# A change to a kernel

A Trainium2 kernel in Tile. Each change is traced through the code before it is run; then its result is given, and at the end why.

## The inputs

From the reference program:

~~~python
D_MODEL = 1024
BATCH = 1
SEQ = 2048
DEPTH = 1
DEC_BATCH = 1
DEC_SEQ = 32
PAST_LEN = 2048
CHUNK = 64
D_MIX = D_MODEL
N_HEADS_ATTN = 8
HEAD_DIM = 64
D_ATTN = N_HEADS_ATTN * HEAD_DIM
D_CONV = D_MIX - D_ATTN
CONV_WIDTH = 3
D_FF = 2816
FFN_CONV_WIDTH = 3
Q_BLOCK = 128
ALPHA = (2 * DEPTH) ** 0.25
BETA = (8 * DEPTH) ** -0.25
LN_EPS = 1e-5
D_IN = 3 * D_ATTN + N_HEADS_ATTN + 3 * D_CONV
SPLITS = [D_ATTN, 2 * D_ATTN, 3 * D_ATTN, 3 * D_ATTN + N_HEADS_ATTN,
          3 * D_ATTN + N_HEADS_ATTN + D_CONV, 3 * D_ATTN + N_HEADS_ATTN + 2 * D_CONV]
kernel_name = "fox_shortconv_convffn_deepnorm_stream_step"
_first_inputs = setup_inputs
_narrow_inputs = setup_inputs
~~~

The reference program's inputs, by name, type and shape:

~~~text
x_prompt: float32 [1, 2048, 1024]
x_sample: float32 [1, 32, 1024]
cache_k: float32 [1, 1, 2048, 8, 64]
cache_v: float32 [1, 1, 2048, 8, 64]
cache_logf: float32 [1, 1, 2048, 8]
state_mix_conv: float32 [1, 1, 2, 512]
state_ffn_conv: float32 [1, 1, 2, 2816]
w_in: float32 [1, 1024, 3080]
b_f: float32 [1, 8]
conv_w: float32 [1, 3, 512]
conv_b: float32 [1, 512]
w_out: float32 [1, 1024, 1024]
ln1_g: float32 [1, 1024]
ln1_b: float32 [1, 1024]
w_up: float32 [1, 1024, 5632]
ffn_conv_w: float32 [1, 3, 2816]
ffn_conv_b: float32 [1, 2816]
w_down: float32 [1, 2816, 1024]
ln2_g: float32 [1, 1024]
ln2_b: float32 [1, 1024]
~~~

## The kernel

This version passes the check below. Parts that the changes do not touch are left out, as marked.

~~~python
from contextlib import ExitStack
import concourse.bass as bass
import concourse.tile as tile
from concourse import mybir
from concourse._compat import with_exitstack
F32 = mybir.dt.float32
F32R = mybir.dt.float32r
BF16 = mybir.dt.bfloat16
AF = mybir.ActivationFunctionType
ALU = mybir.AluOpType
AX = mybir.AxisListType
PSUM = bass.MemoryType.PSUM
DRAM = bass.MemoryType.DRAM
T = 2048
TS = 32
DM = 1024
KD = 8
H = 8
NG = 4
# ... lines 20 to 25 stand in the diff
    return GT + TS if j == 0 else GT
def wide(g):
    return 528 if g == 0 else 512
class Stores:
    def __init__(self, dma):
        self.dma = dma
        self.waiting = []
    def __call__(self, out, in_):
        self.waiting.append((out, in_))
# ... lines 35 to 38 left out
    def take(self, other):
        self.waiting += other.waiting
        other.waiting = []
class Kernel:
# ... lines 43 to 48 left out
    def dma(self, out, in_, eng=None):
        plain = lambda a: a.bitcast(F32) if a.dtype == F32R else a
        (eng or self.nc.sync).dma_start(plain(out), plain(in_))
    def hi(self, out, in_, eng):
# ... lines 53 to 55 left out
        elif eng == "act":
            nc.scalar.copy(out, in_)
        else:
            nc.vector.tensor_copy(out, in_)
    def lo(self, out, in_, hi):
        self.nc.vector.tensor_tensor(out=out, in0=in_, in1=hi.bitcast(F32), op=ALU.subtract)
    def three(self, out, sh, sl, mh, ml, start, stop, **kw):
        mm = self.nc.tensor.matmul
        mm(out, sh, mh, start=start, stop=False, **kw)
        mm(out, sh, ml, start=False, stop=False, **kw)
        mm(out, sl, mh, start=False, stop=stop, **kw)
# ... lines 67 to 90 left out
    def scratch(self, dp):
        t = lambda n, s, d=F32: dp.tile(s, d, name=n)
        self.KS = [t(f"ks{c}", [H, 132, GT]) for c in range(NG)]
        self.VS = [[t(f"vs{c}_{q}", [4, 128, 4, 128]) for q in range(2)] for c in range(NG)]
        self.QH = [t(f"qh{c}", [512, width(c)]) for c in range(NG)]
        self.QL = [t(f"ql{c}", [512, width(c)]) for c in range(NG)]
        self.KSs = [t(f"kss{c}", [H, 132, GT if c < 4 else TS]) for c in range(5)]
        self.VSn = [t(f"vsn{q}", [TS, 4, 128]) for q in range(2)]
        self.MX = [t(f"mx{j}", [4, 128, KD, 128], F32) for j in range(NG)]
        self.MXs = t("mxs", [128, KD, TS], F32)
        self.AX = [t(f"ax{n}", [128, DM], F32) for n in range(16)]
# ... lines 102 to 108 stand in the diff
        for k in range(KD):
            if wide and k >= 2:
                if k % 3 == 2:
                    big = wide.tile([128, 2176], F32, tag="p", bufs=5, name="xw")
                r = big[:, n * ((k + 1) % 3):n * ((k + 1) % 3) + n]
# ... lines 114 to 119 left out
            self.lo(b, r, a)
            self.x.append((a, b))
    def pieces(self, wp):
# ... lines 123 to 125 left out
        self.order = (m(2, 0) + [v0] + m(3, 1) + [v1] + m(4, 5, 8)) * NG + m(6, 7, 9) * NG
        self.wp = wp
        for t, n, b in (("wr", 1056, 2), ("wh", 1152, 3), ("wl", 1152, 3), ("pad", 112, 1)):
            wp.tile([128, n], F32 if t in ("wr", "pad") else F32R, tag=t, bufs=b, name="at" + t)
# ... lines 130 to 132 left out
    def fetch(self, upto):
        wp = self.wp
        for s in range(len(self.halves), min(upto, 2 * len(self.order))):
            src, w = self.order[s // 2]
            cuts = [slice(0, 4)] if s else [slice(0, 1), slice(1, 2), slice(2, 4)]
            r = wp.tile([128, 4, 264], F32, tag="wr", bufs=2, name="wr")[:, :, :w]
            a, b = (wp.tile([128, 1152], F32R, tag=t, bufs=3, name=t)[:, :4 * w].rearrange("p (k c) -> p k c", k=4)
                    for t in ("wh", "wl"))
# ... lines 141 to 150 left out
    def ahead(self):
# ... lines 152 to 154 left out
    def fetch_out(self, upto, tiles=None):
# ... lines 156 to 160 left out
                a, b = (self.wp.tile([128, 1152], F32R, tag=t, bufs=3, name=t)[:, :DM] for t in ("wh", "wl"))
# ... lines 162 to 165 left out
    def product(self, j, w, half, acc):
        sl = slice(128 * half, 128 * half + 128)
        out = []
        for c0, c1 in ([(0, GT)] if j else [(0, 272), (272, 544)]):
            ps = acc()[:, :c1 - c0]
            for k in range(KD):
                (wh, wl), (xh, xl) = w[k], self.x[k]
                self.three(ps, wh[:, sl], wl[:, sl], xh[:, c0:c1], xl[:, c0:c1], k == 0, k == KD - 1)
                if k % 2 and k < KD - 1:
                    yield 1.3 * (c1 - c0) / GT
            out.append((ps, slice(c0, c1)))
        return out
    def outputs(self, banks):
        out = []
        for ps, c in banks:
# ... lines 181 to 186 left out
    def qkv(self, j, pools, acc):
# ... lines 188 to 190 left out
        st = self.stores
# ... lines 192 to 290 left out
        for s in range(6):
            w = self.weights()
            half, what = divmod(s, 3)
            if what < 2:
                for e in range(2):
                    banks = yield from self.product(j, w, e, acc)
# ... lines 297 to 310 left out
    def conv(self, j, half, pools, acc):
# ... lines 312 to 316 left out
        ys = []
        st = self.stores
        for e in range(2):
# ... lines 320 to 327 left out
            banks = yield from self.product(j, w, 0, acc)
# ... lines 329 to 332 left out
            banks = yield from self.product(j, w, 1, acc)
# ... lines 334 to 341 left out
            wd = GT if j else GT + TS + 2
# ... lines 343 to 350 left out
        for e in range(2):
            i, y = 2 * half + e, ys[e]
            st.flush()
            banks = yield from self.product(j, w, e, acc)
# ... lines 355 to 363 left out
        rows, nt = lf.shape[:2]
# ... lines 365 to 368 left out
    def sums(self, ps, s, shift):
        rows, _, nt = s.shape[:3]
        n = ps.shape[1]
        order = [(0, 0)] + [(x, t) for t in range(1, nt) for x in range(2)] + [(1, 0)]
        for m, (x, t) in enumerate(order):
            self.nc.tensor.matmul(ps[:, 128 * t:], s[:, x, t, :], self.tri[:rows, shift:shift + n - 128 * t],
                                  start=(m == 0), stop=(m == len(order) - 1))
    def rows(self, ev, st, c, dst, n):
        a = ev.tile([8, GT + TS], F32R, tag="kh", bufs=2, name="ch")[:, :n]
        b = ev.tile([8, GT + TS], F32R, tag="kl", bufs=2, name="cl")[:, :n]
        self.hi(a, c, "dve")
        self.lo(b, c, a)
        st(dst[:, 128], a)
        st(dst[:, 130], b)
# ... lines 383 to 388 left out
        st = Stores(self.dma)
# ... lines 390 to 407 left out
        st = Stores(self.dma)
# ... lines 409 to 443 left out
        nc.scalar.activation(p, p, AF.Exp, bias=neg, accum_out=tot)
        nc.vector.reciprocal(r, tot)
        nc.gpsimd.tensor_scalar(p, p, r, 1.0, op0=ALU.mult, op1=ALU.mult)
    def attend(self, j, at, mmp, ptp, op):
        nc = self.nc
        st = Stores(self.dma)
        def load(h, j=j):
            q1 = at.tile([128, GT], F32R, tag="q1", bufs=2, name="q1")
            q2 = self.q2[h % 2]
            r = slice(64 * h, 64 * h + 64)
            self.dma(q1, self.QH[j][r, :GT].unsqueeze(1).to_broadcast([64, 2, GT]))
            self.dma(q2[0:64], self.QL[j][r, :GT])
            k1, k2 = [], []
            for c in range(j + 1):
                a = at.tile([128, GT], F32R, tag="k1", bufs=5, name="k1")
                b = at.tile([66, GT], F32R, tag="k2", bufs=5, name="k2")
                self.dma(a, self.KS[c][h, 0:128])
                self.dma(b, self.KS[c][h, 0:132:2])
                k1.append(a)
                k2.append(b)
            return q1, q2, k1, k2
# ... lines 465 to 471 left out
        def scores(h, i, ins):
            q1, q2, k1, k2 = ins
            qs = slice(128 * i, 128 * i + 128)
# ... lines 475 to 478 left out
                s = mmp.tile([128, GT], F32, tag="mm", name=f"s{j}s")[:, :w]
# ... lines 480 to 485 left out
        def values(h, pair, ps, vv):
# ... lines 487 to 489 left out
            def transposed(m):
                last = m == nk // 2 - 1
# ... lines 492 to 507 left out
            for m in range(nk // 2):
                last = m == nk // 2 - 1
# ... lines 510 to 512 left out
                order = [(0, ph), (1, ph), (1, pl), (0, pl)]
                for s, (x, pp) in enumerate(order):
                    kt = 2 * m + x
                    part = last and x == 1
                    oo = o[:, 128:256] if part else o
                    cs = slice(256, 384) if part else slice(256 * x, 256 * x + 256)
# ... lines 519 to 521 left out
            t0 = at.tile([128, 256], F32, tag="ot", bufs=2, name="ot")[:64]
# ... lines 523 to 531 left out
        todo = None
        for h in range(H):
            for pair in range(2):
# ... lines 535 to 545 left out
                todo = values(h, pair, ps, vv)
        yield from todo
        self.stores.take(st)
    def attend_sample(self, qs, ev, at, mmp, ptp):
        nc = self.nc
        self.stores.flush()
        for q in qs:
# ... lines 553 to 556 left out
            for e in range(4):
                bs = slice(32 * e, 32 * e + 32)
# ... lines 559 to 566 left out
                s = mmp.tile([128, GT], F32, tag="mm", name="ss")[:, :w]
# ... lines 568 to 580 left out
            o = mmp.tile([128, 4, 128], F32, tag="mm", name="osm")
            for c in range(5):
# ... lines 583 to 592 left out
                self.lo(pl[:rows, :w], pt[:rows, :w], ph[:rows, :w])
                for b in range(nb):
                    v = ev.tile([128, 4, 128], F32R, tag="vs", bufs=2, name="vvs")[:rows]
                    if c < 4:
# ... lines 597 to 601 left out
                        self.lo(v[:, :, 64:128], f, v[:, :, 0:64])
                    else:
                        self.dma(v, self.VSn[q])
                    bs = slice(128 * b, 128 * b + 128)
                    nc.tensor.matmul(o, ph[:rows, bs], v, start=(c == 0 and b == 0), stop=False)
                    nc.tensor.matmul(o, pl[:rows, bs], v, start=False, stop=(c == 4))
                yield 4
            t0 = at.tile([128, 256], F32, tag="ot", bufs=2, name="ots")[:, :128]
            for e in range(4):
                es = slice(32 * e, 32 * e + 32)
                nc.scalar.copy(t0[es], o[es, e, :])
            t1 = at.tile([128, 256], F32, tag="os", bufs=2, name="oss")[:, :64]
            nc.vector.tensor_tensor(out=t1, in0=t0[:, 0:64], in1=t0[:, 64:128], op=ALU.add)
            pt = ptp.tile([64, 128], F32, tag="pt", name="ptx")
            nc.tensor.transpose(pt, t1, self.ident)
            t2 = at.tile([128, 256], F32, tag="ot", bufs=2, name="ox")[:64, :128]
# ... lines 618 to 632 stand in the diff
        nc.vector.tensor_scalar(v, mv[:, 1:2], EPS, None, op0=ALU.add)
        nc.scalar.sqrt(s, v)
        nc.vector.scalar_tensor_tensor(out=y, in0=y, scalar=mv[:, 0:1], in1=g[:rows], op0=ALU.subtract, op1=ALU.mult)
        nc.vector.reciprocal(r, s)
        nc.vector.tensor_scalar(e, r, r, v, op0=ALU.mult, op1=ALU.mult)
        nc.vector.tensor_scalar(e, e, -0.5, 1.5, op0=ALU.mult, op1=ALU.add)
        nc.vector.tensor_scalar(r, r, e, None, op0=ALU.mult)
        nc.vector.scalar_tensor_tensor(out=out, in0=y, scalar=r, in1=b[:rows], op0=ALU.mult, op1=ALU.add)
    def row(self, n):
        return self.rp.tile([128, 1060], F32, tag="row", bufs=6, name="row")[:, :n]
    def bank(self, pp):
        return pp.tile([128, 2, GT], F32, tag="b", bufs=4, name="b")
    def turn(self, item, ps, st):
        t, x1, rows = item
        pts = []
        for half in range(2):
            pt = ps().rearrange("p (k c) -> p k c", k=4)[:, :, :rows]
            for k in range(4):
                c = GT * half + 128 * k
                self.nc.tensor.transpose(pt[:, k, :], x1[:, c:c + 128], self.ident[:rows, :rows])
            pts.append(pt)
        xt = self.row(DM).rearrange("p (k c) -> p k c", k=KD)[:, :, :rows]
        for half, pt in enumerate(pts):
            self.nc.scalar.copy(xt[:, 4 * half:4 * half + 4], pt)
# ... lines 657 to 659 left out
        elif t < 8:
# ... lines 661 to 668 left out
    def mix(self, ra, sb, pp):
        nc = self.nc
        st = self.mst = Stores(self.dma)
        raw = lambda: ra.tile([128, DM], F32, tag="raw", bufs=3, name="m")
        def load(t, eng=None):
            rows = 128 if t < 16 else TS
            if t < 16:
                m = raw().rearrange("p (k c) -> p k c", k=KD)
                mh, ml = (ra.tile([128, KD, 128], F32R, tag=f"m{x}{t % 2}", bufs=1, name="m" + x) for x in "hl")
            else:
                m = raw().rearrange("p (k c) -> p k c", k=KD)[:, :, :rows]
                r = self.rp.tile([128, 1060], F32R, tag="row", bufs=6, name="ms")[:, :2 * KD * TS]
                r = r.rearrange("p (x k c) -> p x k c", x=2, k=KD)
                mh, ml = r[:, 0], r[:, 1]
            self.dma(m, self.MX[t // 4][t % 4] if t < 16 else self.MXs, eng)
            with self.tc.high_priority(100):
                self.hi(mh, m, "pool")
                self.lo(ml, m, mh)
            return mh, ml, pp.tile([128, DM], F32, tag="mix", bufs=3, name="mix")[:rows]
        def product(ins, half, k):
            mh, ml, ps = ins
            cs = slice(GT * half, GT * half + GT)
            self.three(ps[:, cs], mh[:, k, :], ml[:, k, :], wh[k][:, cs], wl[k][:, cs], k == 0, k == KD - 1)
        def finish(t, ps):
            rows = 128 if t < 16 else TS
            x = self.wp.tile([128, 4, 264], F32, tag="wr", bufs=2, name="x").rearrange("p a b -> p (a b)")[:rows, :DM]
            self.dma(x, self.i["xp"][128 * t:128 * t + 128] if t < 16 else self.i["xs"])
            st.flush()
            y, x1 = self.row(DM)[:rows], self.row(DM)[:rows]
            for _ in self.norm(sb, x1, y, rows, g, be, lambda cs: nc.vector.scalar_tensor_tensor(
                    out=y[:, cs], in0=x[:, cs], scalar=ALPHA, in1=ps[:, cs], op0=ALU.mult, op1=ALU.add)):
                pass
            nc.scalar.mul(y, x1, ALPHA)
            st(self.AX[t] if t < 16 else self.AXs, y)
            return t, x1, rows
        xt = lambda: pp.tile([128, GT], F32, tag="xt", bufs=2, name="pxt")
        first = {16: load(16, nc.scalar)}
        first[0] = load(0, nc.scalar)
        g = ra.tile([128, DM], F32, tag="g1", bufs=1, name="g1")
        be = ra.tile([128, DM], F32, tag="b1", bufs=1, name="b1")
        first[1] = load(1, nc.scalar)
        self.fetch_out(3)
        self.fetch_out(KD, lambda k: [ra.tile([128, DM], F32R, tag=f"wo{x}{k}", bufs=1, name="wo" + x) for x in "hl"])
        ra.tile([128, 64], F32, tag="pad", bufs=1, name="pad")
        wh, wl = zip(*self.out)
# ... lines 714 to 719 left out
        last = None
        for t in [16] + list(range(16)):
# ... lines 722 to 732 left out
            last = finish(t, ins[2])
# ... lines 734 to 737 left out
        self.fw, self.halo, self.state, self.news = t("fw", NF, 4), t("halo", NF, 2), t("state", NF, 2), t("news", NF, 2)
# ... lines 739 to 746 left out
    def split(self, w, src, hi="act"):
        self.hi(w[0], src, hi)
        self.lo(w[1], src, w[0])
    def factors(self, a, b):
        sub = lambda o, x, y: self.nc.vector.tensor_tensor(out=o, in0=x, in1=y, op=ALU.subtract)
        b11, b21, b12, b22 = a[:, 0:4], a[:, 4:8], b[:, 0:4], b[:, 4:8]
        yield "b11", b11
        yield "b21", b21
        yield "b22", b22
        sub(b11, b12, b11)
        yield "t1", b11
        sub(b12, b22, b12)
        yield "t3", b12
        sub(b22, b22, b11)
        yield "t2", b22
        sub(b21, b21, b22)
        yield "t4", b21
    LATE = ("t2", "t3", "t4")
    def pair(self, a, b, cols, st):
        for s, v in self.factors(a, b):
# ... lines 767 to 772 left out
            else:
# ... lines 774 to 776 left out
                self.lo(cols(w[:, 1]), v, cols(w[:, 0]))
    def late(self, s):
        for q in range(2):
            v = self.row(1056).rearrange("p (k c) -> p k c", k=2)
            ks = slice(2 * q, 2 * q + 2)
            self.dma(v, self.TD[s][:, ks])
# ... lines 783 to 795 stand in the diff
                if s in todo:
# ... lines 797 to 803 stand in the diff
        add = lambda o, x, y, op: nc.vector.tensor_tensor(out=o, in0=x, in1=y, op=op)
        part = lambda: self.fp.tile([128, 2, 4, 128], F32R, tag="w", bufs=self.RING, name="wp")
        raw = lambda: self.rp.tile([128, DM], F32, tag="wr", bufs=4, name="wr")
# ... lines 807 to 835 stand in the diff
            return r[:, 0:4], r[:, 4:8], a[:, 0:4], a[:, 4:8]
        def sums(g, f):
            if (g, f) not in S:
                a11, a12, a21, a22 = blocks(g, f)
                s1, s2 = (self.fp.tile([128, 4, 128], F32, tag="s", bufs=2, name="s") for _ in range(2))
                add(s1, a21, a22, ALU.add)
                add(s2, s1, a11, ALU.subtract)
                S[g, f] = s1, s2
            return S[g, f]
        def of(g, f, p):
            a11, a12, a21, a22 = blocks(g, f)
            if p == "p7":
                add(a21, a11, a21, ALU.subtract)
            if p == "p3":
                add(a12, a12, sums(g, f)[1], ALU.subtract)
            return {"p1": lambda: a11, "p2": lambda: a12, "p4": lambda: a22, "p7": lambda: a21, "p3": lambda: a12,
                    "p5": lambda: sums(g, f)[0], "p6": lambda: sums(g, f)[1]}[p]()
        def item(g, f, p):
            v = of(g, f, p)
# ... lines 855 to 862 stand in the diff
        for p, v in (("p1", a11), ("p2", a12)):
            w = as_part(self.rp.tile([128, DM], F32R, tag="wr", bufs=4, name="w" + p))
            self.split([w[:, 0], w[:, 1]], v)
            self.W[0, 0, p] = w
        yield
        w = as_part(self.rp.tile([128, 1060], F32R, tag="row", bufs=6, name="wp5"))
        low = self.row(GT).rearrange("p (a b) -> p a b", a=4)
        add(low, a21, a22, ALU.add)
        self.split([w[:, 0], w[:, 1]], low)
        self.W[0, 0, "p5"] = w
        self.held = 3
        yield
        for g in range(2):
            for f in range(NF + 1):
                todo = ["p1", "p6", "p5", "p2", "p7"] if f else ["p1", "p2", "p5", "p6", "p7"]
                if g == 0 and f == 0:
                    todo = todo[3:]
                elif f < NF:
                    while ("u", g, f) not in R:
                        yield
                    yield 1
                    item(g, f, todo.pop(0))
                if f:
# ... lines 886 to 919 stand in the diff
        while self.cost and most and self.held + self.cost <= self.RING:
            self.held += self.cost
            self.cost = next(self.made, 0)
            most -= 1
    def up(self, g, eb, pp, starts=()):
        nc = self.nc
        n = wide(g)
        cuts = [(0, 264), (264, 528)] if g == 0 else [(0, 512)]
        add = lambda o, x, y, op=ALU.add: nc.vector.tensor_tensor(out=o, in0=x, in1=y, op=op)
        starts = list(starts)
        def bank():
            ps = self.bank(pp)
            return ps[:, :, :264] if g == 0 else ps[:, 0]
        def product(ps, f, p, s, start):
            w, x = self.W.pop((g, f, p)), self.X[s][g]
            for b, (c0, c1) in enumerate(cuts):
                out = ps[:, b] if g == 0 else ps
                for k in range(4):
                    self.three(out, w[:, 0, k], w[:, 1, k], x[:, 0, k, c0:c1], x[:, 1, k, c0:c1],
                               start and k == 0, k == 3, skip_group_check=not start)
            self.held -= 1
        def parts(ps, to, h, off, samples):
            prompt = to[:, off:off + 2 * GT]
            if g:
                return [(ps.rearrange("p (q c) -> p q c", q=4),
                         prompt.rearrange("p (q h c) -> p q h c", q=4, h=2)[:, :, h])]
            return [(ps[:, :, 0:256].rearrange("p b (q c) -> p b q c", q=2),
                     prompt.rearrange("p (b q h c) -> p b q h c", b=2, q=2, h=2)[:, :, :, h]),
                    (ps[:, :, 256:264], to[:, samples + 16 * h:samples + 16 * h + 16].rearrange("p (b c) -> p b c", b=2))]
        w = 2 * GT + (TS + 2 if g == 0 else 0)
        live = {}
        def p1(f):
# ... lines 952 to 960 stand in the diff
        def p2(f):
            e = bank()
            product(e, f, "p2", "b21", True)
            with self.tc.high_priority(60):
                for s, o in parts(e, live[f][1], 0, 2, 2 * GT + 4):
                    add(o, s, o)
        def p6(f):
            a, gt = live[f][:2]
            product(a, f, "p6", "t2", False)
            with self.tc.high_priority(60):
                for s, o in parts(a, gt, 1, 2, 2 * GT + 4):
                    nc.scalar.copy(o, s)
        def p5(f):
            live[f][3] = c = bank()
            product(c, f, "p5", "t1", True)
        def p7(f):
            a, gt, val, c = live[f]
            product(a, f, "p7", "t3", False)
            with self.tc.high_priority(60):
                for s, o in parts(a, val, 1, 0, 2 * GT):
                    nc.scalar.copy(o, s)
            with self.tc.high_priority(60):
                for s, o in parts(c, val, 1, 0, 2 * GT):
                    add(o, s, o)
        def p4(f):
            a, gt, val, c = live[f]
            product(a, f, "p4", "t4", False)
            with self.tc.high_priority(60):
                for s, o in parts(a, val, 0, 0, 2 * GT):
                    nc.scalar.copy(o, s)
        def p3(f):
            a, gt, val, c = live[f]
            product(c, f, "p3", "b22", False)
# ... lines 994 to 1009 stand in the diff
            nc.scalar.activation(z, z, AF.Silu)
        def close(f):
            a, gt, val, z = live.pop(f)
# ... lines 1013 to 1019 stand in the diff
                steps.append(lambda: p1(f))
            if f:
                steps += [lambda: p4(f - 1), lambda: p3(f - 1)]
            late = f == 0
            if f < NF:
                steps += [lambda: p2(f)] if late else [lambda: p6(f)]
            if f:
                steps.append(lambda: taps(f - 1))
            if f < NF:
                steps.append(lambda: p5(f))
            if f:
                steps.append(lambda: gate(f - 1))
            if f < NF:
                steps += [lambda: p6(f)] if late else [lambda: p2(f)]
            if f:
                steps.append(lambda: close(f - 1))
            if f < NF:
                steps.append(lambda: p7(f))
            for s in steps:
# ... lines 1039 to 1045 stand in the diff
            self.dma(self.o["ffns"], self.news)
# ... lines 1047 to 1119 stand in the diff
        tc, nc = self.tc, self.nc
        with ExitStack() as top:
            cp = top.enter_context(tc.tile_pool(name="const", bufs=1))
            self.constants(cp)
            self.scratch(top.enter_context(tc.tile_pool(name="scratch", bufs=1, space=DRAM)))
            wst = ExitStack()
            wpool = lambda nm, **kw: wst.enter_context(tc.tile_pool(name=nm, **kw))
            with ExitStack() as st:
# ... lines 1128 to 1132 left out
                acon.tile([128, 48], F32, tag="pad", bufs=1, name="pad")
                ev.tile([128, 16], F32, tag="pad", bufs=1, name="pad")
# ... lines 1135 to 1143 left out
                mmp = pool("mm", 4, space=PSUM)
                ptp = pool("pt", 3, space=PSUM)
                op = pool("op", 1, space=PSUM)
                acc = lambda: mmp.tile([128, GT], F32, tag="mm", name=f"pm")
                qkv = lambda j: self.qkv(j, pools, acc)
                conv = lambda j, half: self.conv(j, half, pools, acc)
                sample = lambda q: self.attend_sample([q], ev, at, mmp, ptp)
# ... lines 1151 to 1154 left out
                merge([(114, [attend(2)]), (150, [qkv(3), together([(44, [sample(0)]), (48, [conv(3, 0)])])])])
                merge([(165, [attend(3)]), (178, [conv(0, 1), together([(44, [sample(1)]), (60, [conv(1, 1), conv(2, 1)])]), conv(3, 1)])])
# ... lines 1157 to 1165 left out
            self.W, self.made, self.held, self.cost = {}, self.left(), 0, None
            right = lambda st: lambda nm, **kw: opened(st)(nm, side="right", **kw)
            with ExitStack() as st:
                pool = right(st)
                last = self.mix(pool("mix"), pool("norm1"), opened(st)("mixp", space=PSUM))
# ... lines 1171 to 1182 stand in the diff
                self.mst.flush()
            def norms():
                self.dma(self.g2, self.i["ln2_g"].to_broadcast([128, DM]))
                self.dma(self.b2, self.i["ln2_b"].to_broadcast([128, DM]))
            lates = [lambda s=s: self.late(s) for s in self.LATE]
            self.up(0, fp, pp, lates[:1] + [self.more] + lates[1:] + [turn, norms])
            self.down(0, fp, pp)
            self.up(1, fp, pp)
            self.down(1, fp, pp)
def together(streams):
    state = [[0.0, total, iter(gens), None] for total, gens in streams]
    while state:
        s = min(state, key=lambda s: s[0] / max(s[1], 1))
        try:
            if s[3] is None:
                s[3] = next(s[2])
            cost = next(s[3])
            s[0] += cost
            yield cost
        except StopIteration:
            try:
                s[3] = next(s[2])
            except StopIteration:
                state.remove(s)
def merge(streams):
    for _ in together(streams):
        pass
def layout(a):
# ... lines 1211 to 1215 left out
    tiles = lambda m: m.reshape(KD, 128, -1).transpose(1, 0, 2)
# ... lines 1217 to 1220 left out
    mm = [two(q, 0), two(q, 1), two(k, 0), two(k, 1)]
# ... lines 1222 to 1225 left out
    state = lambda s, n: s.reshape(2, n, 128).transpose(2, 1, 0)
# ... lines 1227 to 1266 left out
def kernel(**inputs):
# ... lines 1268 to 1272 left out
    ins = {n: nc.dram_tensor(f"in_{n}", x.shape, mybir.dt.from_np(x.dtype), kind="ExternalInput").ap()
# ... lines 1274 to 1280 left out
    state = lambda m: m.reshape(1, 1, 2, -1)
# ... lines 1282 to 1295 left out
~~~

## The check

Each version is built for the chip and then run in the instruction-level simulator with its race detector on. The run must end, and the outputs must be finite and agree with the reference within bounds. A version can fail by a data race, a semaphore race, a deadlock, NaN or inf, wrong values, a read of memory that it has not written, or a refusal by the build. The simulator fills memory that was never written with NaN and refuses most reads of bytes that still belong to an earlier tile. Tile gives a tile its slot at its first write; tiles of one tag take their slots in the order in which the code first writes them, while other ready work may be reordered; a deadlock over slots is found when the kernel is built. The race detector takes semaphore waits and drains, with what follows from them, as order. Queue order serves between TensorE's matmuls and transposes, except in the row-tile case below; on another engine it does not order a compute instruction's write after an earlier compute instruction's read, whatever the distance. It also counts as data races, when nothing orders them, two engines on one PSUM bank and 32-partition quadrant, reads included; two matmuls from different row tiles of one tiling mode into one bank and quadrant; and two Pool instructions in which different Q7 cores both read or both write the same 16 partitions, the cores being counted from each operand's start partition. A wait on an engine's compute instruction covers its earlier compute instructions. Most reads of SBUF or PSUM bytes last written under another tensor's name are refused, padding included.

## Change 1, to the kernel above

~~~diff
--- before.py
+++ after.py
@@ -20,6 +20,8 @@
 GT = 512
 FF = 2816
 NF = 22
+NK = 11
+PAIRED = [f // 2 + NK * (f % 2) for f in range(NF)]
 ALPHA = 2.0 ** 0.25
 EPS = 1e-5
 def width(j):
@@ -102,7 +104,10 @@
         self.AXs = t("axs", [TS, DM], F32)
         self.XT = t("xt", [KD, 128, 2, GT], F32)
         self.TD = {n: t("td" + n, [128, 4, wide(0)], F32) for n in self.LATE}
-        self.ACT = [[t(f"act{g}_{f}", [128, 2 * wide(g)], F32) for f in range(NF)] for g in range(2)]
+        self.V = [[[t(f"v{n}{g}_{k}", [128, c], F32) for n, c in (("a", 1024), ("b", 1024), ("s", 1024), ("d", 512))]
+                   for k in range(NK)] for g in range(2)]
+        self.VM = t("vm", [128, NF, TS], F32)
+        self.TW = [t(f"tw{k}", [128, 4, GT], F32) for k in range(NK)]
     def load_x(self, j, xp, wide=None):
         n = width(j)
         self.x = []
@@ -618,15 +623,16 @@
             nc.vector.tensor_copy(t2, pt)
             for e in range(4):
                 self.dma(self.MXs[64 * (e % 2):64 * (e % 2) + 64, 2 * q + e // 2, :], t2[:, 32 * e:32 * e + 32])
-    def norm(self, sp, out, y, rows, g, b, parts):
-        nc = self.nc
-        st = sp.tile([128, 2, 6], F32, tag="st", bufs=2, name="st")[:rows]
+    def norm(self, sp, out, y, rows, g, b, parts, order=(0, 1), deep=2):
+        nc = self.nc
+        st = sp.tile([128, 2, 6], F32, tag="st", bufs=deep, name="st")[:rows]
+        for c in order:
+            cs = slice(GT * c, GT * c + GT)
+            if parts:
+                parts(cs)
+            nc.vector.bn_stats(st[:, c, :], y[:, cs])
+            yield
         mv = sp.tile([128, 2], F32, tag="mv", bufs=2, name="mv")[:rows]
-        for c in range(2):
-            cs = slice(GT * c, GT * c + GT)
-            parts(cs)
-            nc.vector.bn_stats(st[:, c, :], y[:, cs])
-        yield
         nc.vector.bn_aggr(mv, st.rearrange("p a b -> p (a b)"))
         w = sp.tile([128, 4], F32, tag="sw", bufs=2, name="sw")[:rows]
         v, s, r, e = (w[:, c:c + 1] for c in range(4))
@@ -783,13 +789,15 @@
             self.split([self.X[s][0][:, x, ks] for x in range(2)], v)
     def build(self):
         for k in range(4):
-            r = self.row(1024).rearrange("p (r c) -> p r c", r=2)
-            q = self.row(1024).rearrange("p (r c) -> p r c", r=2)
+            r = self.fp.tile([128, 1060], F32, tag="z", bufs=1, name="r")[:, :2 * GT].rearrange("p (r c) -> p r c", r=2)
+            q = [self.fp.tile([128, 4, 128], F32, tag="s", bufs=2, name="q").rearrange("p a b -> p (a b)")
+                 for _ in range(2)]
             self.dma(r, self.XT[k])
-            self.dma(q, self.XT[k + 4])
+            for x in range(2):
+                self.dma(q[x], self.XT[k + 4][:, x])
             yield
             sub = lambda o, x, y: self.nc.vector.tensor_tensor(out=o, in0=x, in1=y, op=ALU.subtract)
-            b11, b12, b21, b22 = r[:, 0], r[:, 1], q[:, 0], q[:, 1]
+            b11, b12, b21, b22 = r[:, 0], r[:, 1], q[0], q[1]
             src = {"b11": b11, "b21": b21, "b22": b22, "t1": b11, "t3": b12, "t2": b22, "t4": b21}
             todo = {"t1": (b12, b11), "t3": (b22, b12), "t2": (b22, b11), "t4": (b21, b22)}
             for s in self.SETS:
@@ -797,7 +805,26 @@
                     sub(src[s], *todo[s])
                 self.split([self.X[s][1][:, x, k] for x in range(2)], src[s])
                 yield
-    DOWN = [[[0, 1, 2], [3, 4, 5], [6, 7, 16]], [[8, 9, 10, 11], [12, 13, 14, 15]]]
+    DOWN = ("p2", "p1", "p5", "p6", "p3", "p7", "p4")
+    def steps(self, g):
+        out = []
+        sample = iter(range(NF if g == 0 else 0))
+        for p in self.DOWN:
+            for k in range(NK):
+                out.append(("d", g, p, k))
+                for _, f in list(zip(range((0, 3, 3, 3, 3, 2)[min(k, 5)]), sample)):
+                    out.append(("s", f))
+        return out
+    def sources(self, g, p, k):
+        wd = lambda r, c: self.i["w_down"][128 * (k + NK * r):128 * (k + NK * r) + 128, GT * c:GT * c + GT]
+        a, b, s, d = self.V[g][k]
+        tw = self.TW[k]
+        half = lambda v, h: v.rearrange("p (q h c) -> p q h c", q=4, h=2)[:, :, h]
+        return {"p1": (half(a, 0), wd(0, 0)), "p7": (half(a, 1), tw[:, 1]),
+                "p2": (half(b, 0), wd(1, 0)), "p4": (half(b, 1), tw[:, 2]),
+                "p5": (s[:, 0:GT].rearrange("p (q c) -> p q c", q=4), tw[:, 0]),
+                "p6": (s[:, GT:].rearrange("p (q c) -> p q c", q=4), tw[:, 3]),
+                "p3": (d.rearrange("p (q c) -> p q c", q=4), wd(1, 1))}[p]
     RING = 9
     def left(self):
         nc = self.nc
@@ -807,29 +834,34 @@
         loads = []
         for g in range(2):
             loads += [("u", g, f) for f in range(NF)]
-            loads += [("d", g, gi, f) for gi in range(len(self.DOWN[g])) for f in range(NF)]
+            loads += self.steps(g)
         R = {}
         def load(key):
-            r, a = raw(), raw()
+            r = raw()
             if key[0] == "u":
-                f = key[2]
+                a = raw()
+                f = PAIRED[key[2]]
                 self.dma(r, self.i["w_g"][f].rearrange("p a b -> p (a b)"))
                 self.dma(a, self.i["w_val"][f].rearrange("p a b -> p (a b)"))
+                R[key] = r, a
+            elif key[0] == "s":
+                f = key[1]
+                self.dma(r, self.i["w_down"][128 * f:128 * f + 128])
+                R[key] = r
             else:
-                _, g, gi, f = key
-                tiles = self.DOWN[g][gi]
-                n = 128 * len([t for t in tiles if t < 16])
-                t0 = 128 * (tiles[0] - 8 * g)
-                self.dma(r, self.i["w_down"][128 * f:128 * f + 128])
-                self.dma(a[:, :n], self.ACT[g][f][:, t0:t0 + n])
-                if 16 in tiles:
-                    self.dma(a[:, n:n + TS], self.ACT[g][f][:, 2 * GT:])
-            R[key] = r, a
+                x, w = self.sources(*key[1:])
+                self.dma(r[:, :GT].rearrange("p (q c) -> p q c", q=4), x)
+                self.dma(r[:, GT:], w)
+                R[key] = r
         queue = iter(loads)
-        def more():
-            k = next(queue, None)
-            if k:
-                load(k)
+        ahead = [next(queue)]
+        free = [4]
+        def more(n=0):
+            free[0] += n
+            while ahead[0] and free[0] >= (2 if ahead[0][0] == "u" else 1):
+                free[0] -= 2 if ahead[0][0] == "u" else 1
+                load(ahead[0])
+                ahead[0] = next(queue, None)
         S = {}
         def blocks(g, f):
             r, a = (x.rearrange("p (a b) -> p a b", a=8) for x in R["u", g, f])
@@ -855,8 +887,9 @@
             w = part()
             self.split([w[:, 0], w[:, 1]], v)
             self.W[g, f, p] = w
-        self.more = more
+        self.more = lambda: more(2)
         as_part = lambda w: w[:, :DM].rearrange("p (x a b) -> p x a b", x=2, a=4)
+        free[0] -= 2
         more()
         yield
         a11, a12, a21, a22 = blocks(0, 0)
@@ -886,34 +919,35 @@
                     for p in ("p4", "p3"):
                         yield 1
                         item(g, f - 1, p)
-                    more()
                     R.pop(("u", g, f - 1))
                     S.pop((g, f - 1))
+                    more(2)
                 if f < NF:
                     for p in todo:
                         yield 1
                         item(g, f, p)
-            for gi, tiles in enumerate(self.DOWN[g]):
-                n = 128 * len([t for t in tiles if t < 16])
-                for f in range(NF):
-                    yield 3
-                    if (gi, f) != (0, 0):
-                        more()
-                    r, a = R.pop(("d", g, gi, f))
+            if g == 0:
+                sm, self.gated = [], False
+            for key in self.steps(g):
+                if key[0] == "s" and not len(sm):
+                    while not self.gated:
+                        yield
+                    m = raw()[:, :NF * TS].rearrange("p (f c) -> p f c", f=NF)
+                    self.dma(m, self.VM)
+                    for q in range(2):
+                        v = self.fp.tile([128, DM], F32R, tag="yx", bufs=2, name="sm")[:, :NK * 2 * TS]
+                        v = v.rearrange("p (f x c) -> p f x c", f=NK, x=2)
+                        self.split([v[:, :, 0], v[:, :, 1]], m[:, NK * q:NK * q + NK])
+                        sm += [v[:, f] for f in range(NK)]
+                yield 2
+                r = R.pop(key)
+                parts = []
+                for h in range(2):
                     v = part().rearrange("p x a b -> p x (a b)")
-                    if 16 in tiles:
-                        self.split([v[:, 0, :n], v[:, 1, :n]], a[:, :n])
-                        self.split([v[:, 0, n:n + TS], v[:, 0, n + TS:n + 2 * TS]], a[:, n:n + TS])
-                    else:
-                        self.split([v[:, 0, :n], v[:, 1, :n]], a[:, :n])
-                    ws = []
-                    for h in range(2):
-                        w = part().rearrange("p x a b -> p x (a b)")
-                        self.split([w[:, 0], w[:, 1]], r[:, GT * h:GT * h + GT])
-                        ws.append(w)
-                    self.W["d", g, gi, f] = v, ws
-            if g == 0:
-                more()
+                    self.split([v[:, 0], v[:, 1]], r[:, GT * h:GT * h + GT])
+                    parts.append(v)
+                self.W[key] = (sm[key[1]], parts) if key[0] == "s" else parts
+                more(1)
     def refill(self, most=100):
         if self.cost is None:
             self.cost = next(self.made)
@@ -952,9 +986,9 @@
             a, gt, val = bank(), self.row(1060), self.row(2 * n)
             live[f] = [a, gt, val, None]
             product(a, f, "p1", "b11", True)
-            nc.vector.tensor_copy(gt[:, 0:2], self.halo[:, f])
+            nc.vector.tensor_copy(gt[:, 0:2], self.halo[:, PAIRED[f]])
             if g == 0:
-                nc.vector.tensor_copy(gt[:, 2 * GT + 2:2 * GT + 4], self.state[:, f])
+                nc.vector.tensor_copy(gt[:, 2 * GT + 2:2 * GT + 4], self.state[:, PAIRED[f]])
             with self.tc.high_priority(60):
                 for s, o in parts(a, gt, 0, 2, 2 * GT + 4):
                     nc.scalar.copy(o, s)
@@ -994,16 +1028,16 @@
             with self.tc.high_priority(60):
                 for s, o in parts(c, gt, 1, 2, 2 * GT + 4):
                     add(o, s, o)
-            nc.vector.tensor_copy(self.halo[:, f], gt[:, 2 * GT:2 * GT + 2])
+            nc.vector.tensor_copy(self.halo[:, PAIRED[f]], gt[:, 2 * GT:2 * GT + 2])
             if g == 0:
-                nc.vector.tensor_copy(self.news[:, f], gt[:, 2 * GT + TS + 2:2 * GT + TS + 4])
+                nc.vector.tensor_copy(self.news[:, PAIRED[f]], gt[:, 2 * GT + TS + 2:2 * GT + TS + 4])
             z = eb.tile([128, 1060], F32, tag="z", bufs=1, name="z")[:, :w]
             live[f][3] = z
-            nc.scalar.activation(z, gt[:, 0:w], AF.Identity, bias=self.fw[:, f, 3:4], scale=self.fw[:, f, 0:1])
+            nc.scalar.activation(z, gt[:, 0:w], AF.Identity, bias=self.fw[:, PAIRED[f], 3:4], scale=self.fw[:, PAIRED[f], 0:1])
         def taps(f):
             a, gt, val, z = live[f]
             for tap in (1, 2):
-                nc.vector.scalar_tensor_tensor(out=z, in0=gt[:, tap:tap + w], scalar=self.fw[:, f, tap:tap + 1],
+                nc.vector.scalar_tensor_tensor(out=z, in0=gt[:, tap:tap + w], scalar=self.fw[:, PAIRED[f], tap:tap + 1],
                                                in1=z, op0=ALU.mult, op1=ALU.add)
         def gate(f):
             z = live[f][3]
@@ -1013,7 +1047,42 @@
             add(val[:, :2 * GT], val[:, :2 * GT], z[:, :2 * GT], ALU.mult)
             if g == 0:
                 add(val[:, 2 * GT:], val[:, 2 * GT:], z[:, 2 * GT + 2:], ALU.mult)
-            self.dma(self.ACT[g][f], val)
+                self.dma(self.VM[:, PAIRED[f]], val[:, 2 * GT:])
+            if f % 2:
+                sums(f // 2, self.even_val, val)
+            else:
+                self.even_val = val
+        pool = lambda o, x, y, op: nc.gpsimd.tensor_tensor(out=o, in0=x, in1=y, op=op)
+        extra = lambda: eb.tile([128, DM], F32, tag="yx", bufs=2, name="yx")
+        later = []
+        def after(n, fn):
+            later.append([n, fn])
+        def sums(k, va, vb):
+            half = lambda v, h: v[:, :2 * GT].rearrange("p (q h c) -> p q h c", q=4, h=2)[:, :, h]
+            a, b, c, d = self.V[g][k]
+            a11, a21, a12, a22 = half(va, 0), half(va, 1), half(vb, 0), half(vb, 1)
+            self.dma(b, vb[:, :2 * GT])
+            ss = extra()
+            s1, s2 = (ss[:, GT * x:GT * x + GT].rearrange("p (q c) -> p q c", q=4) for x in range(2))
+            pool(s1, a21, a22, ALU.add)
+            pool(a21, a11, a21, ALU.subtract)
+            pool(s2, s1, a11, ALU.subtract)
+            pool(a12, a12, s2, ALU.subtract)
+            after(3, lambda: self.dma(a, va[:, :2 * GT]))
+            after(3, lambda: self.dma(c, ss))
+            after(5, lambda: self.dma(d.rearrange("p (q c) -> p q c", q=4), a12))
+        def weight_sums(x):
+            k, cs = x // 2, slice(256 * (x % 2), 256 * (x % 2) + 256)
+            t = extra().rearrange("p (b c) -> p b c", b=4)
+            for r in range(2):
+                rows = 128 * (k + NK * r)
+                self.dma(t[:, 2 * r:2 * r + 2],
+                         self.i["w_down"][rows:rows + 128].rearrange("p (h c) -> p h c", h=2)[:, :, cs])
+            pool(t[:, 0], t[:, 1], t[:, 0], ALU.subtract)
+            pool(t[:, 1], t[:, 3], t[:, 1], ALU.subtract)
+            pool(t[:, 3], t[:, 3], t[:, 0], ALU.subtract)
+            pool(t[:, 2], t[:, 2], t[:, 3], ALU.subtract)
+            after(4, lambda: self.dma(self.TW[k][:, :, cs], t))
         for f in range(NF + 1):
             steps = []
             if f < NF:
@@ -1039,7 +1108,17 @@
                 s()
                 if starts:
                     starts.pop(0)()
+                for x in later:
+                    x[0] -= 1
+                for x in [x for x in later if not x[0]]:
+                    later.remove(x)
+                    x[1]()
                 self.refill()
+            if g == 0 and 0 < f:
+                weight_sums(f - 1)
+        for x in later:
+            x[1]()
+        self.gated = True
         if g:
             self.dma(self.o["ffnp"], self.halo)
         else:
@@ -1047,73 +1126,119 @@
     def down(self, g, sb, pp):
         nc = self.nc
         build = self.build() if g == 0 else iter(())
-        for gi, tiles in enumerate(self.DOWN[g]):
-            rows = lambda t: 128 if t < 16 else TS
-            n = 128 * len([t for t in tiles if t < 16])
-            banks = {}
-            last = g == 1 and gi == 1
-            head = 2 if gi == 0 else 0
-            tail = 3 if last else 2
-            def add(t, f):
-                v, ws = self.W["d", g, gi, f]
-                if t not in banks:
-                    banks[t] = self.bank(pp)
-                ah, al = v[:, 0], v[:, 1]
-                start, stop = f == 0, f == NF - 1
-                for h in range(2):
-                    wh, wl = ws[h][:, 0], ws[h][:, 1]
-                    ps = banks[t][:, h]
-                    if t < 16:
-                        ts = slice(128 * tiles.index(t), 128 * tiles.index(t) + 128)
-                        self.three(ps, ah[:, ts], al[:, ts], wh, wl, start, stop)
-                    else:
-                        steps = [(2 * TS, wh), (TS, wl)]
-                        for rr, ww in (reversed(steps) if stop else steps):
-                            nc.tensor.matmul(ps[:rr], ah[:, n:n + rr], ww,
-                                             start=start and rr > TS, stop=stop and rr > TS)
-            def free(f):
-                self.W.pop(("d", g, gi, f))
-                self.held -= 3
+        spare = lambda: sb.tile([128, DM], F32, tag="yx", bufs=2, name="y")
+        self.K = {}
+        y = {}
+        todo = []
+        def residual(t, tile):
+            y[t] = tile[:128 if t < 16 else TS]
+            self.dma(y[t], self.AX[t] if t < 16 else self.AXs)
+        def finish(t, order):
+            rows = 128 if t < 16 else TS
+            norm = self.norm(sb, y[t], y[t], rows, self.g2, self.b2, None, order, 6)
+            yield from norm
+            self.dma(self.o["y"][128 * t:128 * t + 128] if t < 16 else self.o["ys"], y[t])
+            y.pop(t)
+        def work():
+            while todo:
+                try:
+                    next(todo[0])
+                    return
+                except StopIteration:
+                    todo.pop(0)
+        def take(s, h, c):
+            def of(q):
+                o = y[8 * g + 2 * q + h][:, GT * c:GT * c + GT]
+                with self.tc.high_priority(60):
+                    nc.vector.tensor_tensor(out=o, in0=self.K[s][q], in1=o, op=ALU.add)
+            return of
+        def banks():
+            b = [self.bank(pp) for _ in range(2)]
+            return [b[q // 2][:, q % 2] for q in range(4)]
+        def sample(f):
+            m, ws = self.W.pop(("s", f))
+            start, stop = f == 0, f == NF - 1
+            both = m.rearrange("p x c -> p (x c)")
+            for h in range(2):
+                steps = [(2 * TS, both, 0), (TS, m[:, 0], 1)]
+                for rr, mm, x in (reversed(steps) if stop else steps):
+                    nc.tensor.matmul(small[:rr, h], mm, ws[h][:, x], start=start and x == 0, stop=stop and x == 0)
+            self.held -= 2
+            self.refill()
+        def product(p, s, start, each, head=0, tail=0):
+            if start:
+                self.K[s] = banks()
+            def add(q, k):
+                v, w = self.W["d", g, p, k]
+                qs = slice(128 * q, 128 * q + 128)
+                self.three(self.K[s][q], v[:, 0, qs], v[:, 1, qs], w[:, 0], w[:, 1],
+                           start and k == 0, k == NK - 1, skip_group_check=not start)
+            def free(k):
+                self.W.pop(("d", g, p, k))
+                self.held -= 2
                 self.refill()
-            for t in tiles:
-                for f in range(head):
-                    add(t, f)
-            for f in range(head):
-                free(f)
-            for f in range(head, NF - tail):
-                for t in tiles:
-                    add(t, f)
-                free(f)
-                if gi:
+                work()
+                if p != "p2":
                     next(build, None)
-            todo = iter(())
-            for t in tiles:
-                for f in range(NF - tail, NF):
-                    add(t, f)
-                if t == tiles[-1]:
-                    for f in range(NF - tail, NF):
-                        free(f)
-                m = rows(t)
-                y = self.row(DM)[:m]
-                self.dma(y, self.AX[t] if t < 16 else self.AXs)
-                ps = banks[t].rearrange("p a b -> p (a b)")
-                def total(cs, t=t, m=m, y=y, ps=ps):
-                    if t == 16:
-                        lo = self.row(GT)[:TS]
-                        nc.scalar.copy(lo, ps[TS:2 * TS, cs])
-                        nc.vector.tensor_tensor(out=y[:, cs], in0=lo, in1=y[:, cs], op=ALU.add)
-                    nc.vector.tensor_tensor(out=y[:, cs], in0=ps[:m, cs], in1=y[:, cs], op=ALU.add)
-                def close(t=t, m=m, y=y, total=total):
-                    norm = self.norm(sb, y, y, m, self.g2, self.b2, total)
-                    next(norm)
-                    yield
-                    next(norm, None)
-                    self.dma(self.o["y"][128 * t:128 * t + 128] if t < 16 else self.o["ys"], y)
-                c = close()
-                next(c)
-                next(todo, None)
-                todo = c
-            next(todo, None)
+            for q in range(4):
+                for k in range(head):
+                    add(q, k)
+            for k in range(NK - tail):
+                if k >= head:
+                    for q in range(4):
+                        add(q, k)
+                if k >= head - 1:
+                    for x in range(head if k == head - 1 else 1):
+                        free(k - (head - 1 - x) if k == head - 1 else k)
+                        if p == "p2" and g == 0:
+                            while [w for w in self.W if w[0] == "s"]:
+                                sample(min(w[1] for w in self.W if w[0] == "s"))
+            for q in range(4):
+                for k in range(NK - tail, NK):
+                    add(q, k)
+                if q == 3:
+                    for k in range(NK - tail, NK):
+                        free(k)
+                each(q)
+        if g == 0:
+            small = pp.tile([128, 2, GT], F32, tag="b", bufs=4, name="bs")
+        for q in range(4):
+            residual(8 * g + 2 * q, self.row(DM))
+        product("p2", "b", True, take("b", 0, 0), head=2)
+        if g == 0:
+            residual(16, self.row(DM))
+            low = self.row(DM)[:TS]
+            for h in range(2):
+                cs = slice(GT * h, GT * h + GT)
+                nc.scalar.copy(low[:, cs], small[TS:2 * TS, h])
+                nc.vector.tensor_tensor(out=y[16][:, cs], in0=small[:TS, h], in1=y[16][:, cs], op=ALU.add)
+            nc.vector.tensor_tensor(out=y[16], in0=low, in1=y[16], op=ALU.add)
+            todo.append(finish(16, (0, 1)))
+        product("p1", "a", True, take("a", 0, 0), head=2 if g == 0 else 0)
+        for q in range(4):
+            residual(8 * g + 2 * q + 1, self.row(DM) if q < 2 else spare())
+        product("p5", "b", True, take("b", 1, 1))
+        product("p6", "a", False, take("a", 0, 1))
+        product("p3", "b", False, take("b", 0, 1))
+        todo += [finish(8 * g + 2 * q, (0, 1)) for q in range(4)]
+        product("p7", "a", False, take("a", 1, 1), tail=2)
+        ends = [finish(8 * g + 2 * q + 1, (1, 0)) for q in range(4)]
+        firsts = iter(ends)
+        def first():
+            for e in firsts:
+                next(e)
+                yield
+        todo.append(first())
+        last = take("a", 1, 0)
+        def end(q):
+            last(q)
+            next(ends[q])
+            if q:
+                for _ in ends[q - 1]:
+                    pass
+        product("p4", "a", False, end, head=2, tail=4)
+        for _ in ends[3]:
+            pass
         for _ in build:
             pass
     def run(self):
@@ -1171,12 +1296,13 @@
             wst.close()
             self.fp = fp = right(top)("feed")
             pp = opened(top)("feedp", space=PSUM)
+            fp.tile([128, DM], F32, tag="yx", bufs=2, name="yx")
             fp.tile([128, 1060], F32, tag="z", bufs=1, name="z")
             fp.tile([128, 4, 128], F32, tag="s", bufs=2, name="s")
             self.refill()
             self.open_sets(fp, self.LATE)
             self.g2, self.b2 = (fp.tile([128, DM], F32, name=nm) for nm in ("g2", "b2"))
-            fp.tile([128, 176], F32, tag="pad", bufs=1, name="pad")
+            fp.tile([128, 112], F32, tag="pad", bufs=1, name="pad")
             def turn():
                 ps = self.bank(pp)
                 self.turn(last, lambda it=iter(range(2)): ps[:, next(it)], self.mst)
~~~

### Trace

1. The diff in order.
   - `PAIRED`: new feature-tile order.
   - Scratch: `ACT` gives way to DRAM tiles `V`, `VM`, `TW`.
   - `norm`: gains `order` and `deep`; `mv` moves after the loop.
   - `build`: uses tags "z" and "s" instead of "row".
   - `DOWN`, `steps`, `sources`: seven products of 11 k each.
   - `left`: counted loads on tag "wr" (4 slots), sample tiles `m` and `sm`, new costs.
   - `up`: `PAIRED` indices, Pool sums, tag "yx" (2 slots), deferred DMAs.
   - `down`: rewritten; PSUM tag "b" holds `small` plus sets "a" and "b".
   - `run`: adds the yx tile; pad 176 becomes 112.

2. `PAIRED` gives 0,11,1,12,...,10,21. Even f gives tile k, odd gives k+11. Loads, halo, state, news, fw and VM all take it. `wd(r, c)` reads rows 128*(k+11r). Sample key f uses natural f for both `w_down` and VM. The indices agree.

3. Is the algebra right? In `sums`, s1=a21+a22, a21:=a11-a21, s2=s1-a11, a12:=a12-s2. `b` is stored before a12 changes, and `a` is emitted after a21 changes, so p1,p7,p2,p4,p5,p6,p3 read a11, S3, a12, a22, S1, S2, S4. The weights: t0=B12-B11, t1=B22-B12, t3=B22-t0, t2=B21-t3, which match slots 0,1,3,2 in `sources`. Outputs: (0,0)=p2+p1; (1,1)=p5+(p1+p6+p7); (0,1)=(p1+p6)+(p5+p3); (1,0)=p1+p6+p7+p4. This is the Winograd form with T4 negated, so p4 is added. Values agree.

4. Accumulation across products. p6, p7 and p4 run with start False after the DVE read a. The Trainium skill's PSUM page says reads leave `has_written` alone and a matmul without `first_mm` adds where the bit is set. p1 set them and no other start touches those banks. `small` has its own two banks; f=0 starts with the 64-row matmul, f=21 ends with it by `reversed`. Rows 32..63 get only low×high. Correct.

5. PSUM slots. "b" has 4 slots of 2 banks. p2 takes two and `small` one. p1's second tile needs a slot freed by `take` on old b or by the copies of `small`; both are emitted before p1. p5's new b follows all reads of the old. No cycle.

6. Deferred DMAs on yx. A middle f has 10 steps. close(odd) is step 9: `after(3)` counts 2 there, 1 at p7, 0 after the next p1. weight_sums falls between p7 and p1; its `after(4)` fires after p6. The next yx tile comes about ten steps later, so two slots suffice. At f=22 the previous weight tile fires after gate, ahead of the new `ss` in close. The remainder is flushed by `for x in later: x[1]()`.

7. Row slots, 6. After close(f+1), val_f and val_{f+1} last until a few steps into iteration f+3; with gt_{f+2}, val_{f+2} and gt_{f+3} that makes 5. val_{f+3} is first written at p7, after both stores. In down: four even y, then y16 and `low` make six; finish(16) has three calls and completes within p1's eleven frees, so the two odd rows get slots. The other two odd tiles use yx, whose `sm` tiles end with the last sample.

8. Does any load precede its store? For g=0, `left` stops at the first "s" key until `self.gated`. It is set False when the last up item is made, which precedes the last product, so it cannot overwrite the later True. Before that, only p2 k=0..2 and s0..s2 are loaded. Needed: b of k≤2, stored by close(5). For g=1 no gate exists; 4 items made plus 4 loads reach k=7, stored at close(15), while these loads begin near f=20. Reads follow writes.

9. The ring of 9 parts. A bare `yield` leaves cost None and ends the refill, retried later. Down p2: k0 and k1 are made; free(0) makes s0,s1,s2 (held 8); the sampling loop drains them and makes up to k4, then held is 8 with no sample. Then free(1) makes s9, and sampling continues to k5. Sample counts 3×4+2×5=22 end at k=9; `zip` with range first loses none. p4's tail of 4 needs k7..k10, held 8. It fits. p7 tail 2 plus p4 head 2 is also 8.

10. Tag "wr": counting starts at 4, less 2 for wp1 and wp2, returned by `self.more`. But `m = raw()` is uncounted. When created, s0,s1,s2 and p2k2 fill all four slots. Does m block itself? Its DMA needs one release, for example s0's split, coded after m. That split reads only r and writes "w" parts, with no dependence on m or sm, so it can proceed first; then m is loaded. Later loads wait behind m, which its own splits release. No cycle.

11. Generators in down. `finish` yields twice, so evens use 8 of p7's 11 work calls, after their four contributions. first() runs in p4's seven frees before the tail, giving four stats of half 1, complete after p7. end(q) adds (1,0), runs half 0 and closes q-1. Live `st` tiles are at most 4 plus transients against 6. mv and sw are allocated only at closing.

12. build: 4×8=32 yields against 66 calls after p2, so it ends before g=1 sums claim "s". r in "z" waits for the last close; q pairs use two slots. Each q half is loaded before use.

13. Engine legality: Pool operands are all SBUF F32 at partition 0; DVE takes one PSUM input. [128,4,128] views match on both DMA sides.

14. Space: yx adds 8192 B; four more `st` tiles are roughly offset by 64 fewer pad words. Row 25440, wr 16384, w 36864, z 4240, s 4096, g2/b2 8192, yx 8192, and seven g=0 sets, if each is unshared, at least 118272: at least 221680 B, above 208 KiB. The old total already exceeded 208 KiB by that reading, so the reserve must differ; the set and constant shapes are left out. The total cannot be formed.

15. Weighing: no certain fault was found. The riskiest new access is `m` taking a fifth wr tile, closed by s0's split being independent of it; unformed SBUF space is the remaining risk. The forecast is a pass.

Verdict before the run: it passes the check (chance of passing: 77 in 100).

### Result

The version passed the check.

## Why change 1 passed

A near version produced NaN or inf:

~~~text
NonfiniteError: vm_206 has 8192 nan elements, 9.090909090909092%
~~~

From that version to this one:

~~~diff
--- before.py
+++ after.py
@@ -813,5 +813,5 @@
             for k in range(NK):
                 out.append(("d", g, p, k))
-                for f in [f for f, _ in zip(sample, range((0, 3, 3, 3, 3, 2)[min(k, 5)]))]:
+                for _, f in list(zip(range((0, 3, 3, 3, 3, 2)[min(k, 5)]), sample)):
                     out.append(("s", f))
         return out
@@ -928,7 +928,9 @@
                         item(g, f, p)
             if g == 0:
-                sm = []
+                sm, self.gated = [], False
             for key in self.steps(g):
                 if key[0] == "s" and not len(sm):
+                    while not self.gated:
+                        yield
                     m = raw()[:, :NF * TS].rearrange("p (f c) -> p f c", f=NF)
                     self.dma(m, self.VM)
@@ -1117,4 +1119,5 @@
         for x in later:
             x[1]()
+        self.gated = True
         if g:
             self.dma(self.o["ffnp"], self.halo)
@@ -1199,5 +1202,5 @@
                 each(q)
         if g == 0:
-            small = self.bank(pp)
+            small = pp.tile([128, 2, GT], F32, tag="b", bufs=4, name="bs")
         for q in range(4):
             residual(8 * g + 2 * q, self.row(DM))
~~~

The easiest place to break is the order in which the code emits the store and the read of `VM`. `left` is a generator that `refill` advances while `up(0)` is still running, so `self.dma(m, self.VM)` can be emitted before the last gated samples are stored. Each store, `self.dma(self.VM[:, PAIRED[f]], val[:, 2 * GT:])`, is emitted in `close(f)`, and `close(21)` comes only in the trip f = 22.

The near version had no gate. Its message counts 8192 NaN in `vm_206`. The tile holds 128·22·32 = 90112 elements and one feature tile holds 128·32 = 4096, so exactly two of 22 were missing. In close order these are likely f = 20 and 21, `PAIRED` 10 and 21; the message does not name them.

The passing version sets `self.gated = False` once the last up item is made. It then yields in `while not self.gated: yield`, and sets `self.gated = True` only after the step loop and the flush of `later`. A bare yield gives cost None, which ends that `refill`, so the read of `VM` is emitted in `down(0)`, behind all 22 stores.

The deciding rule comes from the code and the message: dependencies follow the order of emission, so a read emitted before its store finds unwritten memory. No semaphore repairs that order.

On a chip. No chip run of this version is shown, and a pass in the simulator leaves that open.

The trace in hindsight. The forecast was right. Step 8 decided it: `left` stops at the first "s" key until `self.gated`, and False is set before the final True. Step 9 supplied the reason the stop works, cost None.

Step 11 is false at "they use 8 of p7's 11 work calls". Each even `finish` yields twice, and the fourth is closed by the next call, so 9 are used; 9 still fit in 11.

Step 15 named the `wr` slot of `m` as the riskiest access, while the near run shows that the moment when `VM` is read was. Step 14 could not form the SBUF total because shapes are left out; the pass settles that the build found room. It also settles for this build the doubt of step 10 about `m` as a fifth `wr` tile.

To carry over. When a generator that prefetches is advanced from inside the loop producing its data, find the last store that each read needs and check that it is emitted before the read, whether by a gate or because the read comes enough steps later, and that a gate, where there is one, is reset before it is set.
